# A change to a kernel

A Trainium2 kernel in raw Bass. Each change is traced through the code before it is run; then its result is given, and at the end why.

## The inputs

From the reference program:

~~~python
D_MODEL = 1024
BATCH = 1
SEQ = 512
DEPTH = 2
N_A_LAYERS = DEPTH // 2
N_B_LAYERS = DEPTH - N_A_LAYERS
PLE_DIM = 256
NORM_EPS = 1e-6
DN_HEADS = 8
DN_DK = 128
DN_DV = 128
DN_CONV = 4
DN_CHUNK = 64
DN_QK = DN_HEADS * DN_DK
DN_V = DN_HEADS * DN_DV
DN_IN = 2 * DN_QK + 2 * DN_V + 2 * DN_HEADS
DIL_CONFIGS = ((128, 1), (512, 4), (2048, 16))
N_ATT_GROUPS = len(DIL_CONFIGS)
HEAD_DIM = 128
Q_PER_GROUP = 4
KV_PER_GROUP = 2
Q_REP = Q_PER_GROUP // KV_PER_GROUP
ATT_BLOCK = 128
ALIBI_MAX = 8.0
Q_WIDTH = N_ATT_GROUPS * Q_PER_GROUP * HEAD_DIM
KV_WIDTH = N_ATT_GROUPS * 2 * KV_PER_GROUP * HEAD_DIM
ATT_OUT = Q_PER_GROUP * HEAD_DIM
MOE_GROUPS = 4
MOE_EXPERTS_PER_GROUP = 8
MOE_EXPERTS = MOE_GROUPS * MOE_EXPERTS_PER_GROUP
MOE_TOPK = 2
MOE_HIDDEN = 512
MOE_BLOCK = 128
kernel_name = 'yoco_deltanet_dilated_hmoe'
~~~

The reference program's inputs, by name, type and shape:

~~~text
x: float32 [1, 512, 1024]
p: float32 [2, 1, 512, 256]
a_norm: float32 [1, 1024]
a_w_in: float32 [1, 1024, 4112]
a_conv: float32 [1, 4, 3072]
a_A_log: float32 [1, 8]
a_dt_bias: float32 [1, 8]
a_o_norm: float32 [1, 128]
a_w_out: float32 [1, 1024, 1024]
kv_norm: float32 [1024]
w_kv: float32 [1024, 1536]
k_norm: float32 [3, 128]
b_norm: float32 [1, 1024]
b_w_q: float32 [1, 1024, 1536]
b_q_norm: float32 [1, 3, 128]
b_w_out: float32 [1, 512, 1024]
ffn_norm: float32 [2, 1024]
w_router_group: float32 [2, 1024, 4]
b_router_group: float32 [2, 4]
w_router_expert: float32 [2, 1024, 32]
b_router_expert: float32 [2, 32]
w1: float32 [2, 32, 1024, 512]
w3: float32 [2, 32, 1024, 512]
w2: float32 [2, 32, 512, 1024]
ple_norm: float32 [2, 1024]
w_ple_gate: float32 [2, 1024, 1024]
w_ple_proj: float32 [2, 256, 1024]
~~~

## The kernel

This version passes the check below. Parts that the changes do not touch are left out, as marked.

~~~python
from contextlib import ExitStack
import concourse.bass as bass
from concourse import mybir
import numpy as np
F32 = mybir.dt.float32
BF16 = mybir.dt.bfloat16
F32R = mybir.dt.float32r
I32 = mybir.dt.int32
ACT = mybir.ActivationFunctionType
ALU = mybir.AluOpType
AX = mybir.AxisListType
P = 128
D = 1024
SEQ = 512
NT = SEQ // P
# ... lines 16 to 19 left out
HEADS, DK = 8, 128
# ... lines 21 to 25 left out
EXPERTS = MG * ME
PAIRS = EXPERTS // 2
# ... lines 28 to 33 left out
RING = 6
def wait(eng, sem, value):
    if isinstance(value, int) and value <= 0:
        return
    eng.wait_ge(sem, value)
class Chain:
    def __init__(self, eng, sem, start=0):
        self.eng, self.sem, self.n, self.start = eng, sem, 0, start
# ... lines 42 to 50 left out
class Ring:
    def __init__(self, buf, landed):
        self.buf, self.landed = buf, landed
        self.free, self.takes = [None] * RING, [0] * RING
# ... lines 55 to 58 left out
    def arrived(self, pe, slot, i=0):
        pe.wait_ge(self.landed[slot], (self.takes[slot] + 1 + i) * 16)
    def taken(self, slot, sem, value):
        self.takes[slot] += 1
        self.free[slot] = (sem, value)
    def flat(self, slot, n=4096):
        return self.buf[:, slot, 0:n]
class Net:
    pass
def bcast(ap, axis, n):
    shape = list(ap.shape)
    shape.insert(axis, n)
    return ap.unsqueeze(axis).to_broadcast(shape)
PIECES, SLOTS_IN_RING = 6, 10
QUARTERS = 4
TURN = 5
GATE = 0
LOGITS, ODD = MG + EXPERTS, 64
def piece_slot(q, m):
    return (PIECES * q + m) % SLOTS_IN_RING, (PIECES * q + m) // SLOTS_IN_RING
# ... lines 79 to 81 left out
def slot_memory(k, slot):
    if slot < RING:
        return k.ring[:, slot, :]
    return k.ring2[:, slot - RING, :] if slot < RING + 2 else k.ring3[:, slot - RING - 2, :]
def pieces_in_slot(slot):
    return (PAIRS * PIECES - 1 - slot) // SLOTS_IN_RING + 1
def load_expert_pair(k, layer, pair, load):
    for m, w in enumerate((k.w1, k.w3, k.w2)):
        for half in range(2):
            load(2 * m + half, w[layer, half][bass.ds(pair, 1), :, :].rearrange("q p x -> (q p) x"))
def prefetch_experts(sp, k, layer, slots=range(RING)):
# ... lines 93 to 102 left out
def gate(k, layer, half):
# ... lines 104 to 107 left out
def embedded(k, layer, half):
    memory = (k.early_p, k.late_p)[half]
# ... lines 110 to 127 left out
def norm_scalar_rows(act, k, s, arrived=None, tiles=range(0, NT, 2)):
# ... lines 129 to 146 left out
def norm_vector_rows(dve, k, s, arrived=None, tiles=range(1, NT, 2)):
# ... lines 148 to 207 left out
PAIR = 2
def input_scalar(act, k, g):
# ... lines 210 to 218 left out
    for b in range(1, DC, 2):
        act.wait_ge(g.turned, b + 1)
        for c in chunks_of(b):
            last = act.activation(turned_into(k, b)[:, c % 2, :], turned_in(k, b)[:, c % 2, :], ACT.Copy,
                                  scale=k.g_a[:, c:c + 1])
# ... lines 224 to 246 left out
def turned_into(k, b):
    at = b // NT * PAIR * P
# ... lines 249 to 269 left out
        last = pe.matmul(k.bank[2 + j][part_of(j), :], k.w_ab[:, c, :], k.xnT[:, c, :], start=(c < PARTS),
                         stop=(c >= DC - PARTS), skip_group_check=True)
# ... lines 272 to 277 left out
        last = pe.matmul(k.bank[2][:, t * 2 * HEADS:(t + 1) * 2 * HEADS], k.by_gate[:, t * P:(t + 1) * P], k.folded[:, :],
                         start=True, stop=True)
    last.then_inc(g.ab, 1)
def gates_pool(pool, k, g):
    pool.memset(k.by_gate, 0.0).then_inc(g.cleared, 1)
    pool.wait_ge(g.consts, 32)
    first = k.ident[:, 0:2 * HEADS]
    for j in range(1, PARTS):
# ... lines 286 to 288 left out
        first = k.folded[:, :]
# ... lines 290 to 363 left out
     s.Z, s.Ts, s.kS, s.r, s.u, s.us, s.dS, s.St, s.o, s.osq, s.oss, s.ln_o, s.rn_o, s.og_step, s.og, s.low, s.olow, s.w_late) = (
# ... lines 365 to 393 left out
def delta(k, loads, following):
    g = gate_semaphores(k)
    done, added = k.sem("dn_done"), k.sem("dn_added")
    s = delta_semaphores(k)
    R = k.R
    bank = k.bank
# ... lines 400 to 408 left out
    low, high = slice(0, P // 2), slice(P // 2, P)
    sides = ((slice(0, P), slice(0, P)), (low, high))
    with nc_block(k) as block:
        @block.tensor
        def _(pe):
# ... lines 414 to 558 left out
            first = queries_keys(0)
# ... lines 560 to 590 left out
        def _(dve):
# ... lines 592 to 735 left out
        def _(act):
# ... lines 737 to 777 left out
            def root(h):
                act.wait_ge(s.oss, h + 1)
                act.activation(k.rnorm[:, 2, :], bank[2][:, :], ACT.Ln, bias=k.eps[:, 0:1],
                               scale=1.0 / DK).then_inc(s.ln_o, 1)
# ... lines 782 to 807 left out
        def _(pool):
# ... lines 809 to 815 left out
        def _(sp):
            per = P // BLOCK
            def weights(h, what):
                landed = (s.qk_landed, s.vz_landed)[what]
# ... lines 820 to 832 left out
            def scatter(group):
                sp.wait_ge(s.flipped, group + 1)
                for which, src in ((0, k.Tb), (1, k.Lb)):
                    for r in range(per):
# ... lines 837 to 839 left out
                        at = 64 * group + 16 * r
# ... lines 841 to 888 left out
    (s.proj, s.sq, s.sums, s.ln, s.rn, s.out, s.scaled, s.vproj, s.v, s.xh, s.xh_odd, s.xq, s.low) = (
        k.sem(f"{tag}_{name}") for name in
        ("proj", "sq", "sums", "ln", "rn", "out", "scaled", "vproj", "v", "xh", "xh_odd", "xq", "low"))
# ... lines 892 to 895 left out
     s.added) = (
# ... lines 897 to 909 left out
def root(act, k, s, n, bank):
# ... lines 911 to 915 left out
    act.activation(k.rnorm[:, n % 2, :], k.rnorm[:, n % 2, :], ACT.Exp, scale=-0.5).then_inc(s.rn, 1)
# ... lines 917 to 924 left out
        out, bank, rnorm = in_residues(out), residues(bank[:, :]), residues(rnorm)
    else:
        bank = bank[:, :]
    dve.scalar_tensor_tensor(out, bank, gain, rnorm, ALU.mult, ALU.mult).then_inc(s.out, 1)
class Keys:
# ... lines 930 to 936 left out
    def tensor(self, pe):
        k, s, bank = self.k, self.s, self.k.bank
        def sums(j):
            pe.wait_ge(s.low, j + 1)
# ... lines 941 to 986 left out
    def scalar(self, act):
        k, s, bank = self.k, self.s, self.k.bank
        act.activation(k.xn_last[:, HALF:], k.H[:, AHEAD, HALF:], ACT.Square, accum_out=k.ss[:, 0:1]).then_inc(s.ss, 1)
        act.wait_ge(s.var, 1)
        act.activation(k.std[:, AHEAD:NT], k.var[:, AHEAD:NT], ACT.Sqrt).then_inc(s.std, 1)
        act.wait_ge(s.rstd, 1)
        act.activation(k.xn_last[:, 0:HALF], k.H[:, AHEAD, 0:HALF], ACT.Copy, scale=k.rstd[:, AHEAD:NT]).then_inc(s.xn_odd, 1)
        act.wait_ge(s.turned, 2)
        for c in range(4):
            last = act.activation(k.xnT[:, 4 + c, AHEAD * P:], bank[7][:, c * P:(c + 1) * P], ACT.Copy,
                                  scale=k.g_kv[:, 4 + c:5 + c])
        last.then_inc(s.xnT_odd, 1)
        act.activation(k.xhT[:, 4:8, AHEAD * P:], bank[7][:, :].rearrange("p (c n) -> p c n", c=4),
                       ACT.Copy).then_inc(s.xh_odd, 1)
# ... lines 1001 to 1007 left out
        for c in range(DC):
            act.activation(k.xhT[:, c, :], k.xhT[:, c, :], ACT.Copy, scale=k.g_b[:, c:c + 1]).then_inc(s.xq, 1)
    def vector(self, dve):
        k, s, bank = self.k, self.s, self.k.bank
# ... lines 1012 to 1020 left out
        low = bank[6][:, :].rearrange("p (c n) -> p c n", c=4)
        dve.tensor_tensor(k.xnT[:, 0:4, AHEAD * P:], low, bcast(k.g_kv[:, 0:4], 2, P), ALU.mult).then_inc(s.xnT, 1)
        dve.tensor_copy(k.xhT[:, 0:4, AHEAD * P:], low).then_inc(s.xh, 1)
# ... lines 1024 to 1033 left out
def attention(k, preceding, load_out, following):
    kv, q, s = feature_semaphores(k, "kf"), feature_semaphores(k, "qf"), attend_semaphores(k)
    keys = Keys(k, kv)
    bank, R = k.bank, k.R
# ... lines 1038 to 1054 left out
    with nc_block(k) as block:
        @block.tensor
        def _(pe):
            def sums(n):
                pe.wait_ge(q.low, n + 1)
                wait(pe, q.ln, n)
# ... lines 1061 to 1079 left out
            def output(out, u, chunks, first, last):
                t, n = place(u)
                w = k.w_out_b
                for c in chunks:
                    ins = pe.matmul(out[:, :], k.aoT[:, c, t * P:(t + 1) * P], w[:, c, n * HALF:(n + 1) * HALF],
                                    start=(c == first), stop=(c == last), skip_group_check=True)
                    if c == last:
                        ins.then_inc(s.done, 1)
            def scores(b):
# ... lines 1089 to 1091 left out
                wait(pe, s.biased, 2 * b)
# ... lines 1093 to 1103 left out
            def combine(b):
# ... lines 1105 to 1108 left out
                wait(pe, s.out, b)
# ... lines 1110 to 1122 left out
            for b in range(-2, NB):
# ... lines 1124 to 1130 left out
                if unit >= 0:
# ... lines 1132 to 1137 left out
                    if unit >= 2:
                        pe.wait_ge(s.added, unit - 1)
# ... lines 1140 to 1150 left out
            for u in range(2 * NT):
                if u in (3, 4):
                    pe.wait_ge(s.added, EARLY_UNITS)
# ... lines 1154 to 1160 left out
        def _(dve):
# ... lines 1162 to 1186 left out
            def add(out_bank, u, times):
                t, n = place(u)
                out = k.H[:, t, n * HALF:(n + 1) * HALF]
                dve.wait_ge(s.done, times)
                if EARLY_UNITS < times <= 2 * EARLY_UNITS:
                    dve.wait_ge(s.added, u + 1)
                dve.tensor_tensor(out, out, out_bank[:, :], ALU.add).then_inc(s.added, 1)
# ... lines 1194 to 1199 left out
            for b in range(-2, NB):
                if 0 <= b + 1 < NB:
                    biased(b + 1)
                if b >= 0:
                    dve.wait_ge(s.turned, b + 1)
                    wait(dve, s.O, b)
# ... lines 1206 to 1218 left out
        def _(act):
# ... lines 1220 to 1229 left out
            for b in range(-2, NB):
                if b >= 0:
                    act.wait_ge(s.turned, b + 1)
                    wait(act, s.O, b)
                    act.activation(k.PTa, bank[TURNED][:, :], ACT.Copy).then_inc(s.PTa, 1)
# ... lines 1235 to 1238 left out
                if b >= 0:
                    act.wait_ge(s.O, b + 1)
                    act.activation(k.aoT[:, blocks[b][0], blocks[b][1]::4], bank[OUT][:, 0:P],
                                   ACT.Copy).then_inc(s.out, 1)
# ... lines 1243 to 1248 left out
        def _(pool):
# ... lines 1250 to 1254 left out
        def _(sp):
# ... lines 1256 to 1259 left out
def route_semaphores(k, layer):
    s = norm_semaphores(k, f"rt{layer}")
    (s.stored, s.tokens, s.logits, s.gdiff, s.gexp, s.ediff, s.eexp, s.chosen, s.ranks, s.most, s.steps, s.places,
     s.parts, s.extra, s.sums, s.cleared, s.both, s.even, s.odd, s.blank, s.p, s.product, s.kept) = (
        k.sem(f"rt{layer}_{name}") for name in
# ... lines 1265 to 1269 left out
        last = pe.matmul(out[:, :], memory.inputs[:, c, t * P:(t + 1) * P], memory.weights[:, c, :],
                         start=(c == 0), stop=(c == 1))
# ... lines 1272 to 1279 left out
def keep_half(act, k, s, tiles):
    for t in tiles:
        act.wait_ge(s.product, NT if t >= 2 else t + 1)
        act.activation(k.product[:, t, :], k.bank[product_bank(t)][:, :], ACT.Copy).then_inc(s.kept, 1)
EARLY_SECOND = 2
# ... lines 1285 to 1291 left out
def keep_second(act, k, s):
    act.wait_ge(s.parts, 1)
    for t in range(EARLY_SECOND):
        act.wait_ge(s.product, NT + t + 1)
        act.activation(k.y[:, t * HALF:(t + 1) * HALF], k.bank[early_bank(t)][:, :], ACT.Copy).then_inc(s.kept, 1)
# ... lines 1297 to 1300 left out
        last = pe.matmul(k.bank[c % 2][c % 2 * ODD:c % 2 * ODD + LOGITS, :], k.w_router[:, layer, c, :], k.xnT[:, c, :],
                         start=(c < 2), stop=(c >= DC - 2), skip_group_check=True)
# ... lines 1303 to 1318 left out
        last = pe.matmul(out, k.ones_b, k.M[:, u, :], start=(u == 0), stop=(u == NT - 1))
    last.then_inc(s.ranks, 1)
def route_scalar(act, k, s, layer):
# ... lines 1322 to 1329 left out
    for t in range(1, NT, 2):
        act.activation(k.xn[:, t, :], k.H[:, t, :], ACT.Copy, scale=k.rstd[:, t:t + 1]).then_inc(s.xn_odd, 1)
    act.wait_ge(s.sums, 1)
    act.wait_ge(s.cleared, 1)
    act.activation(k.by_expert[0:LOGITS, :], k.bank[0][0:LOGITS, :], ACT.Copy).then_inc(s.even, 1)
# ... lines 1335 to 1341 left out
def route_vector(dve, k, s, layer):
# ... lines 1343 to 1359 left out
    dve.tensor_copy(k.aux[:, :, :, 0:2], bcast(places, 2, PAIRS)).then_inc(s.places, 1)
# ... lines 1361 to 1367 left out
    dve.tensor_tensor(k.gd[:, :, :], gl, bcast(k.gm[:, :], 2, MG), ALU.subtract).then_inc(s.gdiff, 1)
# ... lines 1369 to 1386 left out
    dve.tensor_tensor(k.ed[:, :], k.m2[:, :], k.m1[:, :], ALU.subtract).then_inc(s.ediff, 1)
# ... lines 1388 to 1398 left out
def weigh_tokens(dve, k, s):
# ... lines 1400 to 1414 left out
    dve.tensor_tensor(parts[:, :, :, :, 2], weights, parts[:, :, :, :, 1], ALU.subtract).then_inc(s.parts, 1)
def count_passes(dve, k, s, layer):
# ... lines 1417 to 1421 left out
    dve.tensor_scalar(k.extra[:, layer:layer + 1], k.most_i[:, :], SLOTS.bit_length() - 1,
                      None, ALU.logical_shift_right).then_inc(s.extra, 1)
# ... lines 1424 to 1428 left out
def expert_semaphores(k, tag):
    s = Net()
    (s.slots, s.shift, s.ids, s.weighed, s.held, s.index, s.weight, s.weight_now, s.xg, s.xturned, s.xT, s.half0, s.half2,
     s.half4, s.h1, s.h3, s.silu, s.hidden, s.hidden_turned, s.hT, s.yps, s.high, s.low, s.Sb,
     s.spread, s.added, s.fetching, s.quarter, s.refilled) = (
         k.sem(f"{tag}_{name}") for name in
         ("slots", "shift", "ids", "weighed", "held", "index", "weight", "weight_now", "xg", "xturned", "xT", "half0", "half2",
          "half4", "h1", "h3", "silu", "hidden", "hidden_turned", "hT", "yps", "high", "low", "Sb",
          "spread", "added", "fetching", "quarter", "refilled"))
    s.last_landed = [k.sem(f"{tag}_last_landed{n}") for n in range(QUARTERS - 1)]
    return s
def build_slots(dve, k, s, pair, i, alone=False):
    if not alone:
        wait(dve, s.ids, i)
        wait(dve, s.weighed, i)
        wait(dve, s.shift, i)
# ... lines 1445 to 1449 left out
    dve.tensor_scalar(ranks, ranks, float(SLOTS), None, ALU.subtract).then_inc(s.shift, 1)
def identify_tokens(pe, k, s, pair, i, alone=False, bank=4):
    pe.wait_ge(s.slots, i + 1)
    if not alone and bank == 4:
        wait(pe, s.xT, 2 * i)
    for t in range(NT):
        last = pe.matmul(k.bank[bank][:, 0:2], k.slot1h[:, t, :],
                         k.aux[:, t, bass.ds(pair, 1), 0:2].rearrange("p q s -> p (q s)"),
                         start=(t == 0), stop=(t == NT - 1))
# ... lines 1459 to 1461 left out
        last = pe.matmul(k.bank[5][:, 0:6], k.slot1h[:, t, :],
                         k.aux[:, t, bass.ds(pair, 1), 2:8].rearrange("p q s -> p (q s)"),
                         start=(t == 0), stop=(t == NT - 1))
    last.then_inc(s.weighed, 1)
def place_slots(dve, k, s, pair, i, alone=False, bank=4):
# ... lines 1467 to 1470 left out
    if not alone:
        wait(dve, s.xg, 16 * i)
# ... lines 1473 to 1477 left out
        last = dve.tensor_reduce(k.slot_weight[half, bass.ds(pair, 1)], k.bank[5][half, 3 * e:3 * e + 3], AX.X, ALU.add)
    last.then_inc(s.weight, 1)
def fetch_rows(pool, k, s, layer, i, alone=False):
    pool.wait_ge(s.index, i + 1)
    if not alone:
        wait(pool, s.xturned, 2 * i)
    pool.sem_inc(s.fetching, 1)
    pool.indirect_dma_start(
        out=k.xg[:, :], out_offset=None, in_=k.rows[layer][:, :],
        in_offset=bass.IndirectOffsetOnAxis(ap=k.index[:, 0:1], axis=0),
        bounds_check=SEQ - 1, oob_is_err=False).then_inc(s.xg, 16)
# ... lines 1489 to 1495 left out
        last = pe.transpose(k.bank[4 + half][:, c * P:(c + 1) * P], k.xg[:, 4 * half + c::DC], k.ident)
# ... lines 1497 to 1503 left out
def hidden(dve, k, s, i):
    dve.wait_ge(s.silu, i + 1)
    dve.wait_ge(s.h3, i + 1)
    dve.tensor_tensor(k.h[:, :], k.h[:, :], k.bank[1][:, :], ALU.mult).then_inc(s.hidden, 1)
def parts_of(k, n):
    return [part[:, n * HALF:(n + 1) * HALF] for part in (k.high, k.low)]
def mark_tokens(dve, k, s, pair, i, alone=False):
    if not alone:
        wait(dve, s.high, 2 * i)
        wait(dve, s.spread, 8 * i)
    dve.wait_ge(s.weight, i + 1)
# ... lines 1515 to 1522 stand in the diff
                                 ALU.subtract).then_inc(s.low, 1)
def add_results(dve, k, s, i, js):
    for j in js:
        n, t = j // NT, j % NT
        dve.wait_ge(s.spread, 8 * i + j + 1)
        out = k.H[:, t, n * HALF:(n + 1) * HALF]
        dve.tensor_tensor(out, out, k.bank[6 + j % 2][:, :], ALU.add).then_inc(s.added, 1)
# ... lines 1530 to 1549 stand in the diff
def spread(pe, k, s, i, js, alone=False):
    for j in js:
        n, t = j // NT, j % NT
        if j == js[0]:
            pe.wait_ge(s.Sb, i + 1)
            pe.wait_ge(s.low, 2 * i + n + 1)
        if not alone or j >= 2:
            wait(pe, s.added, 8 * i + j - 1)
        for m, part in enumerate(parts_of(k, n)):
            last = pe.matmul(k.bank[6 + j % 2][:, :], k.Sb[:, t * P:(t + 1) * P], part, start=(m == 0), stop=(m == 1))
        last.then_inc(s.spread, 1)
def expert_up(pe, k, m, half, memory, out, done, arrived, each=None):
    if arrived:
        arrived(2 * m + half)
    w = memory(2 * m + half).rearrange("p (c e n) -> p c e n", e=2, c=DC // 2)
    for c in range(DC // 2):
        at = half * DC // 2 + c
        for e in range(2):
            last = pe.matmul(out[e * SLOTS:(e + 1) * SLOTS, :], k.xT[:, at, e * SLOTS:(e + 1) * SLOTS], w[:, c, e, :],
                             start=(at == 0), stop=(at == DC - 1))
        if each and c < DC // 2 - 1:
            last.then_inc(each, 1)
    last.then_inc(done, 1)
def expert_turn(pe, k, s, i):
    pe.wait_ge(s.hidden, i + 1)
    for c in range(FC):
        last = pe.transpose(k.bank[0][:, c * P:(c + 1) * P], k.h[:, c::FC], k.ident)
    last.then_inc(s.hidden_turned, 1)
def expert_down(pe, k, s, i, memory, arrived, alone=False):
    pe.wait_ge(s.hT, i + 1)
    if not alone:
        wait(pe, s.low, 2 * i)
    for c in range(FC):
        slot = 4 + c // 2
        if arrived and c % 2 == 0:
            arrived(slot)
        for n in range(2):
            last = down_product(pe, k, memory(slot), c, n)
            if c == FC - 1:
                last.then_inc(s.yps, 1)
        if c == 1:
            last.then_inc(s.half4, 1)
def down_product(pe, k, piece, c, n):
    w = quarter(piece, c % 2 * 2 + n).rearrange("p (e n) -> p e n", e=2)
    for e in range(2):
        last = pe.matmul(k.bank[2 + n][e * SLOTS:(e + 1) * SLOTS, :], k.hT[:, c, e * SLOTS:(e + 1) * SLOTS], w[:, e, :],
# ... lines 1596 to 1630 stand in the diff
SECOND_IDS = 7
def experts_tensor(pe, k, s, r, layer):
    R = k.R
    landed = landed_counts(k, layer)
    def pair(j, q, first=False, second=False, last=False):
        i = TURN * j + q
        memory = lambda m: slot_memory(k, piece_slot(q, m)[0])
        def arrived(m):
            if second and m == 4:
                pe.wait_ge(s.refilled, 16 * (QUARTERS - 1))
            slot, time = piece_slot(q, m)
            sem, base = landed[slot]
            pe.wait_ge(sem, j * (16 * TURN * PIECES // SLOTS_IN_RING) + (base + 16 * (time + 1)))
        if not (last or first):
# ... lines 1645 to 1647 left out
        expert_up(pe, k, 0, 0, memory, k.bank[0], s.half0, arrived, s.quarter if first else None)
        pe.wait_ge(s.xT, 2 * i + 2)
        if first:
            identify_weights(pe, k, s, i + 1, i + 1)
        expert_up(pe, k, 0, 1, memory, k.bank[0], s.h1, arrived)
        if first:
            pe.wait_ge(r.extra, 1)
            pe.wait_ge(r.kept, NT + EARLY_SECOND)
        else:
            spread(pe, k, s, i - 1, (0, 1))
        expert_up(pe, k, 1, 0, memory, k.bank[1], s.half2, arrived)
        if not first:
            spread(pe, k, s, i - 1, (2, 3))
        expert_up(pe, k, 1, 1, memory, k.bank[1], s.h3, arrived)
        if not first:
            spread(pe, k, s, i - 1, (4, 5))
        if not last:
            turn_rows(pe, k, s, i + 1, 0)
        expert_turn(pe, k, s, i)
        if not first:
# ... lines 1668 to 1674 stand in the diff
    early_second(pe, k, r)
    pe.wait_ge(r.parts, 1)
    identify_weights(pe, k, s, 0, 0)
    turn_rows(pe, k, s, 0, 0)
    turn_rows(pe, k, s, 0, 1)
    pe.wait_ge(r.kept, 3)
    identify_tokens(pe, k, s, 1, 1, bank=SECOND_IDS)
    turns = PAIRS // TURN
    for q in range(TURN):
        pair(0, q, first=(q == 0), second=(q == 1))
    with pe.Fori(1, turns) as j:
# ... lines 1686 to 1694 stand in the diff
            place_slots(dve, k, s, i + 1, i + 1)
        if not last:
            weigh_slots(dve, k, s, i + 1, i + 1)
        if not first:
            add_results(dve, k, s, i - 1, range(4))
        hidden(dve, k, s, i)
        if not first:
            add_results(dve, k, s, i - 1, (4, 5))
        if not last:
            evacuate_rows(dve, k, s, layer, i + 1, 0)
        if not first:
            add_results(dve, k, s, i - 1, (6, 7))
        mark_tokens(dve, k, s, i, i)
        if not last:
            evacuate_rows(dve, k, s, layer, i + 1, 1)
        if not (last or second_last):
# ... lines 1711 to 1721 stand in the diff
    weigh_tokens(dve, k, r)
    weigh_slots(dve, k, s, 0, 0)
    build_slots(dve, k, s, 1, 1)
    evacuate_rows(dve, k, s, layer, 0, 0)
    evacuate_rows(dve, k, s, layer, 0, 1)
    place_slots(dve, k, s, 1, 1, bank=SECOND_IDS)
    dve.wait_ge(r.tokens, 16)
    pair(0, first=True)
    with dve.Fori(1, PAIRS - 2) as i:
        pair(i)
# ... lines 1732 to 1740 stand in the diff
    fetch_rows(pool, k, s, layer, 0)
    with pool.Fori(1, PAIRS) as i:
        fetch_rows(pool, k, s, layer, i)
def ended(s, n):
    i, m = n // PIECES, n % PIECES
    return s.frees[m], (i + 1) * (2 if m == PIECES - 1 else 1)
def experts_loads(sp, k, s, r, layer):
    landed = [sem for sem, _ in landed_counts(k, layer)]
    def refill_first(m, src):
        if m == 4:
            slot = piece_slot(1, m)[0]
            for n in range(QUARTERS):
                if n < QUARTERS - 1:
                    sp.wait_ge(s.quarter, n + 1)
                else:
                    sp.wait_ge(*ended(s, 0))
                sp.dma_start(quarter(slot_memory(k, slot), n), quarter(src, n)).then_inc(
                    s.refilled if n < QUARTERS - 1 else landed[slot], 16)
    def load_last(m, src):
        if m == PIECES - 1:
            slot = piece_slot(0, m)[0]
            sem, count = ended(s, PAIRS * PIECES - 1 - SLOTS_IN_RING)
            sp.wait_ge(sem, count)
            for at, (c, n) in enumerate(LAST_ORDER):
                which = c % 2 * 2 + n
                sp.dma_start(quarter(slot_memory(k, slot), which), quarter(src, which)).then_inc(
                    s.last_landed[at] if at < QUARTERS - 1 else landed[slot], 16)
    def load_of(j, q, pieces=range(PIECES)):
        def load(m, src):
            if m not in pieces:
                return
            slot = piece_slot(q, m)[0]
            n = PIECES * q + m
            if j is not None and n >= SLOTS_IN_RING:
                sem, count = ended(s, n - SLOTS_IN_RING)
                sp.wait_ge(sem, j * (TURN * (2 if sem is s.yps else 1)) + count)
            elif j is not None:
                sem, count = ended(s, TURN * PIECES + n - SLOTS_IN_RING)
                sp.wait_ge(sem, (j - 1) * (TURN * (2 if sem is s.yps else 1)) + count)
            elif n >= SLOTS_IN_RING:
                sp.wait_ge(*ended(s, n - SLOTS_IN_RING))
            sp.dma_start(slot_memory(k, slot), src).then_inc(landed[slot], 16)
# ... lines 1783 to 1785 left out
    load_expert_pair(k, layer, 1, load_of(None, 1, (1,)))
    sp.wait_ge(r.logits, 1)
    sp.wait_ge(s.xg, 16)
    load_expert_pair(k, layer, 1, load_of(None, 1, (0,)))
    load_expert_pair(k, layer, 1, refill_first)
    load_expert_pair(k, layer, 1, load_of(None, 1, (5,)))
    for q in range(2, TURN):
        load_expert_pair(k, layer, q, load_of(None, q))
    with sp.Fori(1, PAIRS // TURN) as j:
        for q in range(TURN):
            load_expert_pair(k, layer, TURN * j + q, load_of(j, q))
# ... lines 1797 to 1806 stand in the diff
        if first:
# ... lines 1808 to 1852 stand in the diff
        from_p(pe, k, k.late_p, k.bank[4 + t], t)
AHEAD = NT - 1
def rows_ahead(k, t):
    return (k.xg[:, :], k.xT[:, :, :].rearrange("p c n -> p (c n)"), k.y[:, :])[t]
def turn_ahead(pe, k, a, chunks):
# ... lines 1858 to 1866 left out
def ahead_scalar(act, k, s, a, j):
    t = j // 2
    if j % 2 and t < AHEAD:
        if t == AHEAD - 1:
            load_sqrt_table(act, k)
        act.wait_ge(s.sum, j + 1)
        act.activation(rows_ahead(k, t), k.H[:, t, :], ACT.Square, accum_out=k.ss[:, t:t + 1]).then_inc(a.ss, 1)
        if t == AHEAD - 1:
            act.wait_ge(a.var, 1)
            act.activation(k.std[:, 0:AHEAD], k.var[:, 0:AHEAD], ACT.Sqrt).then_inc(a.std, 1)
            act.wait_ge(a.rstd, 1)
            act.activation(rows_ahead(k, 1), k.H[:, 1, :], ACT.Copy, scale=k.rstd[:, 1:2]).then_inc(a.xn_odd, 1)
            act.activation(k.scrap[:, :], k.eps, ACT.Sigmoid)
    if j == 2 * AHEAD:
        act.wait_ge(s.sum, j + 1)
        act.activation(k.product[:, 0, :], k.H[:, AHEAD, 0:HALF], ACT.Square, accum_out=k.ss[:, AHEAD:NT]).then_inc(a.ss, 1)
        for c in range(1, DC, 2):
            act.wait_ge(a.turned, c + 1)
            act.activation(k.xhT[:, c, 0:AHEAD * P], k.bank[2 + c % 4][:, 0:AHEAD * P], ACT.Copy).then_inc(a.xnT_odd, 1)
            act.wait_ge(a.xnT_odd, c // 2 + 1)
            act.activation(k.xnT[:, c, 0:AHEAD * P], k.xhT[:, c, 0:AHEAD * P], ACT.Copy, scale=k.g_kv[:, c:c + 1])
def ahead_vector(dve, k, s, a, j):
# ... lines 1889 to 1896 left out
    if j == 2 * AHEAD:
        for c in range(0, DC, 2):
            dve.wait_ge(a.turned, c + 1)
            dve.tensor_copy(k.xhT[:, c, 0:AHEAD * P], k.bank[2 + c % 4][:, 0:AHEAD * P]).then_inc(a.xnT, 1)
            dve.wait_ge(a.xnT, c // 2 + 1)
# ... lines 1902 to 1908 stand in the diff
        if j == 0:
            pe.wait_ge(s.gates, 16)
            norm_chunk(pe, s, DC - 4)
        elif j == 1:
            R.arrived(pe, GATE)
        else:
            pe.wait_ge(s.prod, j - 1)
        w = (k.ring3[:, 0, :], R.flat(GATE))[n].rearrange("p (c n) -> p c n", c=DC)
# ... lines 1917 to 1923 left out
        last.then_inc(s.gate, 1)
        if a and j == 2 * AHEAD:
            turn_ahead(pe, k, a, range(DC // 2))
    R.taken(GATE, s.gate, 2 * NT)
def embed_scalar(act, k, s, a, layer):
# ... lines 1929 to 1931 left out
    for j in range(2 * NT):
        act.wait_ge(s.gate, j + 1)
        if j >= 2:
            act.wait_ge(s.sum, j - 1)
        act.activation(k.sg[:, j % 2, :], k.bank[j % 2][:, :], ACT.Sigmoid,
                       scale=k.rstd[:, j // 2:j // 2 + 1]).then_inc(s.sig, 1)
# ... lines 1938 to 1941 left out
def embed_vector(dve, k, s, r, a, layer):
    for c in range(0, DC, 2):
        raw_chunk_vector(dve, k, s, c, k.g_ple[:, layer, :], 4)
    dve.wait_ge(r.kept, NT + EARLY_SECOND)
    for j in range(2 * NT):
        t, n = j // 2, j % 2
        dve.wait_ge(s.sig, j + 1)
        early = k.y[:, t * HALF:(t + 1) * HALF] if t < EARLY_SECOND else None
        product = k.product[:, t, :] if n == 0 else k.bank[4 + t][:, :] if early is None else early
        dve.tensor_tensor(k.sg[:, j % 2, :], k.sg[:, j % 2, :], product, ALU.mult).then_inc(s.prod, 1)
        dve.wait_ge(s.prod, j + 1)
        out = k.H[:, t, n * HALF:(n + 1) * HALF]
        dve.tensor_tensor(out, out, k.sg[:, j % 2, :], ALU.add).then_inc(s.sum, 1)
        if a:
            ahead_vector(dve, k, s, a, j)
def feed_forward(k, layer, following):
# ... lines 1958 to 1992 stand in the diff
            embed_vector(dve, k, e, r, a, layer)
        @block.scalar
# ... lines 1995 to 2002 stand in the diff
                squares_scalar(act, k, e, t)
            deviation(act, k, e)
            embed_scalar(act, k, e, a, layer)
        @block.gpsimd
# ... lines 2007 to 2013 stand in the diff
                sp.dma_start(slot_memory(k, slot), src).then_inc(m.landed, 16)
            for dst, src in embedded(k, layer, 0):
                sp.dma_start(dst, src).then_inc(r.p, 16)
            sp.dma_start(k.early_second_p.weights, w_proj_half(k, layer, 1)).then_inc(r.p, 16)
            experts_loads(sp, k, s, r, layer)
            sp.wait_ge(*ended(s, PAIRS * PIECES - 7))
            for dst, src in embedded(k, layer, 1):
                sp.dma_start(dst, src).then_inc(e.p, 16)
            sp.wait_ge(*ended(s, PAIRS * PIECES - 8))
# ... lines 2023 to 2029 stand in the diff
                following(sp)
            else:
                for t in range(NT):
                    sp.wait_ge(e.sum, 2 * (t + 1))
                    sp.dma_start(k.out_t[:, t, :], k.H[:, t, :]).then_inc(k.s_out, 16)
# ... lines 2035 to 2045 left out
CONSTS = (("ident", P), ("ones", P), ("iota", SLOTS), ("first", EXPERTS), ("eps", 1), ("place", 2 * NT))
TRIANGLES = (("before", P), ("upto", P))
def host_constants():
    i = np.arange(P)
    t = {
        "ident": np.eye(P),
        "ones": np.ones((P, P)),
        "before": (i[:, None] < i[None, :]),
# ... lines 2054 to 2068 left out
def build(nc, t, out):
    with ExitStack() as ctx:
# ... lines 2071 to 2073 left out
        def sb(name, shape, dt=F32):
# ... lines 2075 to 2078 left out
        def sem(name):
            k.sems.append(nc.alloc_semaphore(name=name))
            return k.sems[-1]
        k.sem = sem
        k.bank = [ctx.enter_context(nc.psum_tensor(f"bank{i}", [P, HALF], F32)) for i in range(8)]
# ... lines 2084 to 2101 left out
        k.ident, k.ones, k.iota, k.first, k.eps, k.place = (
            k.consts[:, int(end) - n:int(end)] for (_, n), end in zip(CONSTS, ends))
# ... lines 2104 to 2118 left out
        k.extra = sb("extra", [P, 2], I32)
        k.s_out = k.sem("stored")
        k.R = Ring(k.ring, [k.sem(f"landed{i}") for i in range(RING)])
        k.landed_more = [k.sem(f"landed_more{i}") for i in range(SLOTS_IN_RING - RING)]
# ... lines 2123 to 2229 left out
        def load_first_query(sp):
            sp.dma_start(*group(t["b_w_q"][0], 0, 0)).then_inc(k.R.landed[0], 16)
        for layer in range(2):
# ... lines 2233 to 2252 left out
                k.weight_now = sb("weight_now", [P, 1])
# ... lines 2254 to 2259 left out
                k.Sb = sb("Sb", [P, SEQ], F32R)
                with phase():
                    early_weights = sb("early_weights", [P, 2, HALF])
                k.high, k.low = (sb(name, [P, D], F32R) for name in ("high", "low"))
# ... lines 2264 to 2339 left out
~~~

## The check

Each version is built for the chip and then run in the instruction-level simulator with its race detector on. The run must end, and the outputs must be finite and agree with the reference within bounds. A version can fail by a data race, a semaphore race, a deadlock, NaN or inf, wrong values, a read of memory that it has not written, or a refusal by the build. The simulator fills memory that was never written with NaN and refuses most reads of bytes that still belong to an earlier tile.

## Change 1, to the kernel above

~~~diff
--- before.py
+++ after.py
@@ -1515,8 +1515,8 @@
     dve.tensor_scalar(k.weight_now[:, :], k.slot_weight[:, bass.ds(pair, 1)], 1.0, None,
                       ALU.mult).then_inc(s.weight_now, 1)
     dve.tensor_scalar(k.Sb[:, :], k.token[:, :], k.held[:, bass.ds(pair, 1)], None, ALU.is_equal).then_inc(s.Sb, 1)
-def split_results(dve, k, s, i, ns=range(2)):
-    for n in ns:
+def split_results(dve, k, s, i):
+    for n in range(2):
         high, low = parts_of(k, n)
         dve.wait_ge(s.high, 2 * i + n + 1)
         dve.scalar_tensor_tensor(low, k.bank[2 + n][:, :], k.weight_now[:, 0:1], high, ALU.mult,
@@ -1530,20 +1530,24 @@
 def last_bank(j):
     return (0, 1, 2, 5, 3, 0, 1, 2)[j]
 LAST_BEFORE = {5: 1, 6: 2, 7: 3}
-def add_last(dve, k, s, i, js):
+def split_last(dve, k, last, n):
+    high, low = parts_of(k, n)
+    dve.wait_ge(last.high, n + 1)
+    dve.scalar_tensor_tensor(low, k.bank[2 + n][:, :], k.weight_now[:, 0:1], high, ALU.mult, ALU.subtract).then_inc(last.low, 1)
+def add_last(dve, k, s, js):
     for j in js:
         n, t = j // NT, j % NT
-        dve.wait_ge(s.spread, 8 * i + j + 1)
+        dve.wait_ge(s.spread, j + 1)
         out = k.H[:, t, n * HALF:(n + 1) * HALF]
         dve.tensor_tensor(out, out, k.bank[last_bank(j)][:, :], ALU.add).then_inc(s.added, 1)
-def spread_last(pe, k, s, i):
-    pe.wait_ge(s.Sb, i + 1)
+def spread_last(pe, k, s, marked):
+    pe.wait_ge(*marked)
     for j in range(2 * NT):
         n, t = j // NT, j % NT
         if t == 0:
-            pe.wait_ge(s.low, 2 * i + n + 1)
+            pe.wait_ge(s.low, n + 1)
         if j in LAST_BEFORE:
-            pe.wait_ge(s.added, 8 * i + LAST_BEFORE[j])
+            pe.wait_ge(s.added, LAST_BEFORE[j])
         for q, part in enumerate(parts_of(k, n)):
             last = pe.matmul(k.bank[last_bank(j)][:, :], k.Sb[:, t * P:(t + 1) * P], part, start=(q == 0), stop=(q == 1))
         last.then_inc(s.spread, 1)
@@ -1596,35 +1600,58 @@
                          start=(c == 0), stop=(c == FC - 1), skip_group_check=True)
     return last
 LAST_ORDER = ((2, 0), (3, 0), (2, 1), (3, 1))
-def expert_down_last(pe, k, s, i, memory, arrived):
-    pe.wait_ge(s.hT, i + 1)
-    wait(pe, s.low, 2 * i)
+def last_pieces_arrived(pe, k, s, layer):
+    landed = landed_counts(k, layer)
+    for m in (4, 5):
+        slot, time = piece_slot(0, m)
+        sem, base = landed[slot]
+        pe.wait_ge(sem, PAIRS // TURN * (16 * TURN * PIECES // SLOTS_IN_RING) + base + 16 * (time + 1))
+        for at in range(QUARTERS - 1):
+            if m == 5:
+                pe.wait_ge(s.last_landed[at], 16)
+def expert_down_last(pe, k, s, last_s, layer):
+    landed = landed_counts(k, layer)
+    def arrived(m):
+        slot, time = piece_slot(0, m)
+        sem, base = landed[slot]
+        pe.wait_ge(sem, PAIRS // TURN * (16 * TURN * PIECES // SLOTS_IN_RING) + base + 16 * (time + 1))
+    pe.wait_ge(s.hT, PAIRS)
+    pe.wait_ge(s.low, 2 * (PAIRS - 1))
     arrived(4)
     for c in range(2):
         for n in range(2):
-            last = down_product(pe, k, memory(4), c, n)
-    last.then_inc(s.half4, 1)
+            last = down_product(pe, k, slot_memory(k, 4), c, n)
+    last.then_inc(last_s.half4, 1)
     for at, (c, n) in enumerate(LAST_ORDER):
         if at < QUARTERS - 1:
             pe.wait_ge(s.last_landed[at], 16)
         else:
             arrived(5)
-        last = down_product(pe, k, memory(5), c, n)
+        last = down_product(pe, k, slot_memory(k, 5), c, n)
         if c == FC - 1:
-            last.then_inc(s.yps, 1)
-def expert_scalar(act, k, s, i, alone=False):
-    before = (lambda sem, value: None) if alone else (lambda sem, value: wait(act, sem, value))
+            last.then_inc(last_s.yps, 1)
+def activate_hidden(act, k, s, i, alone=False):
     act.wait_ge(s.h1, i + 1)
-    before(s.hidden_turned, i)
+    if not alone:
+        wait(act, s.hidden_turned, i)
     act.activation(k.h[:, :], k.bank[0][:, :], ACT.Silu).then_inc(s.silu, 1)
     act.wait_ge(s.hidden_turned, i + 1)
     act.activation(k.hT[:, :, :], k.bank[0][:, :].rearrange("p (c n) -> p c n", c=FC), ACT.Copy).then_inc(s.hT, 1)
+def scale_results(act, k, s, i, alone=False):
     act.wait_ge(s.weight_now, i + 1)
-    before(s.low, 2 * i)
-    before(s.spread, 8 * i)
+    if not alone:
+        wait(act, s.low, 2 * i)
+        wait(act, s.spread, 8 * i)
     for n in range(2):
         act.wait_ge(s.yps, 2 * i + n + 1)
         act.activation(parts_of(k, n)[0], k.bank[2 + n][:, :], ACT.Copy, scale=k.weight_now[:, 0:1]).then_inc(s.high, 1)
+def scale_last(act, k, s, last):
+    act.wait_ge(s.weight_now, PAIRS)
+    act.wait_ge(s.low, 2 * (PAIRS - 1))
+    act.wait_ge(s.spread, 8 * (PAIRS - 1))
+    for n in range(2):
+        act.wait_ge(last.yps, n + 1)
+        act.activation(parts_of(k, n)[0], k.bank[2 + n][:, :], ACT.Copy, scale=k.weight_now[:, 0:1]).then_inc(last.high, 1)
 def landed_counts(k, layer):
     return [(k.R.landed[slot], 16 * k.R.takes[slot]) for slot in range(RING)] + [
         (k.landed_more[n], layer * 16 * pieces_in_slot(RING + n)) for n in range(SLOTS_IN_RING - RING)]
@@ -1668,7 +1695,8 @@
             spread(pe, k, s, i - 1, (6, 7))
         if not last:
             turn_rows(pe, k, s, i + 1, 1)
-        (expert_down_last if last else expert_down)(pe, k, s, i, memory, arrived)
+        if not last:
+            expert_down(pe, k, s, i, memory, arrived)
     pe.wait_ge(r.places, 1)
     identify_tokens(pe, k, s, 0, 0)
     first_half(pe, k, r, (3,))
@@ -1686,9 +1714,6 @@
         for q in range(TURN):
             pair(j, q)
     pair(turns, 0, last=True)
-    for slot in range(RING):
-        R.takes[slot] += pieces_in_slot(slot)
-        R.free[slot] = ended(s, SLOTS_IN_RING * (pieces_in_slot(slot) - 1) + slot)
 def experts_vector(dve, k, s, r, layer):
     def pair(i, first=False, second_last=False, last=False):
         if not (first or last):
@@ -1711,11 +1736,6 @@
             build_slots(dve, k, s, i + 2, i + 2)
         if not last:
             split_results(dve, k, s, i)
-            return
-        split_results(dve, k, s, i, (0,))
-        add_last(dve, k, s, i, (0,))
-        split_results(dve, k, s, i, (1,))
-        add_last(dve, k, s, i, range(1, 2 * NT))
     build_slots(dve, k, s, 0, 0)
     place_slots(dve, k, s, 0, 0)
     count_passes(dve, k, r, layer)
@@ -1732,9 +1752,12 @@
     pair(PAIRS - 2, second_last=True)
     pair(PAIRS - 1, last=True)
 def experts_scalar(act, k, s):
-    expert_scalar(act, k, s, 0)
-    with act.Fori(1, PAIRS) as i:
-        expert_scalar(act, k, s, i)
+    activate_hidden(act, k, s, 0)
+    scale_results(act, k, s, 0)
+    with act.Fori(1, PAIRS - 1) as i:
+        activate_hidden(act, k, s, i)
+        scale_results(act, k, s, i)
+    activate_hidden(act, k, s, PAIRS - 1)
 def experts_fetch(pool, k, s, r, layer):
     pool.wait_ge(r.stored, 16 * NT)
     pool.wait_ge(r.blank, 1)
@@ -1797,10 +1820,15 @@
     load_expert_pair(k, layer, PAIRS - 1, load_of(PAIRS // TURN, 0, range(PIECES - 1)))
     load_expert_pair(k, layer, PAIRS - 1, load_last)
 def more_semaphores(k, layer):
-    s = expert_semaphores(k, f"my{layer}")
+    s = Net()
     s.landed, s.done, s.reloaded = (k.sem(f"my{layer}_{name}") for name in ("landed", "done", "reloaded"))
     return s
-def more_experts(eng, k, s, r, layer, body, first=None, then=None):
+def last_semaphores(k, layer):
+    s = Net()
+    s.half4, s.yps, s.high, s.low, s.spread, s.added = (
+        k.sem(f"ml{layer}_{name}") for name in ("half4", "yps", "high", "low", "spread", "added"))
+    return s
+def more_experts(eng, k, m, r, layer, body, first=None, then=None):
     eng.wait_ge(r.extra, 1)
     extra = eng.value_load(k.extra[0:1, layer:layer + 1], min_val=0, max_val=SEQ // SLOTS - 1)
     with eng.If(extra > 0):
@@ -1808,45 +1836,50 @@
             first()
         with eng.Fori(0, extra) as p:
             with eng.Fori(0, PAIRS) as pair:
-                i = p * PAIRS + pair
-                eng.wait_ge(s.done, i + 1)
-                body(i, pair)
+                n = p * PAIRS + pair
+                eng.wait_ge(m.done, n + 1)
+                body(n, PAIRS + n, pair)
         if then:
-            eng.wait_ge(s.done, extra * PAIRS + 1)
+            eng.wait_ge(m.done, extra * PAIRS + 1)
             then()
-def more_tensor(pe, k, s, i, pair):
+def more_tensor(pe, k, s, m, n, i, pair):
+    memory = lambda piece: slot_memory(k, piece)
+    expert_down(pe, k, s, i - 1, memory, None, alone=True)
+    spread(pe, k, s, i - 1, range(NT), alone=True)
+    spread(pe, k, s, i - 1, range(NT, 2 * NT), alone=True)
     identify_tokens(pe, k, s, pair, i, alone=True)
     identify_weights(pe, k, s, pair, i)
     turn_rows(pe, k, s, i, 0)
     turn_rows(pe, k, s, i, 1)
-    pe.wait_ge(s.landed, (i + 1) * (16 * RING))
+    pe.wait_ge(m.landed, (n + 1) * (16 * RING))
     pe.wait_ge(s.xT, 2 * i + 2)
-    memory = lambda m: slot_memory(k, m)
     expert_up(pe, k, 0, 0, memory, k.bank[0], s.half0, None)
     expert_up(pe, k, 0, 1, memory, k.bank[0], s.h1, None)
     expert_up(pe, k, 1, 0, memory, k.bank[1], s.half2, None)
     expert_up(pe, k, 1, 1, memory, k.bank[1], s.h3, None)
     expert_turn(pe, k, s, i)
-    expert_down(pe, k, s, i, memory, None, alone=True)
-    spread(pe, k, s, i, range(NT), alone=True)
-    spread(pe, k, s, i, range(NT, 2 * NT), alone=True)
-def more_vector(dve, k, s, layer, i, pair):
+def more_vector(dve, k, s, m, layer, i, pair):
+    split_results(dve, k, s, i - 1)
+    add_results(dve, k, s, i - 1, range(2 * NT))
+    dve.wait_ge(s.shift, i)
     build_slots(dve, k, s, pair, i, alone=True)
     place_slots(dve, k, s, pair, i, alone=True)
     weigh_slots(dve, k, s, pair, i)
     evacuate_rows(dve, k, s, layer, i, 0)
     evacuate_rows(dve, k, s, layer, i, 1)
+    hidden(dve, k, s, i)
     mark_tokens(dve, k, s, pair, i, alone=True)
-    hidden(dve, k, s, i)
-    split_results(dve, k, s, i)
-    add_results(dve, k, s, i, range(2 * NT))
     dve.wait_ge(s.shift, i + 1)
-    dve.wait_ge(s.added, 8 * i + 8)
-    dve.sem_inc(s.done, 1)
+    dve.wait_ge(s.Sb, i + 1)
+    dve.wait_ge(s.hT, i + 1)
+    dve.sem_inc(m.done, 1)
+def more_scalar(act, k, s, i):
+    scale_results(act, k, s, i - 1, alone=True)
+    activate_hidden(act, k, s, i, alone=True)
 def embed_semaphores(k, layer):
     s = norm_semaphores(k, f"pe{layer}")
-    (s.gate, s.sig, s.prod, s.sum, s.p, s.gates, s.settled) = (
-        k.sem(f"pe{layer}_{name}") for name in ("gate", "sig", "prod", "sum", "p", "gates", "settled"))
+    (s.gate, s.sig, s.prod, s.sum, s.p, s.gates) = (
+        k.sem(f"pe{layer}_{name}") for name in ("gate", "sig", "prod", "sum", "p", "gates"))
     return s
 def second_half(pe, k, tiles):
     for t in tiles:
@@ -1902,7 +1935,6 @@
             dve.tensor_scalar(k.xnT[:, c, 0:AHEAD * P], k.xhT[:, c, 0:AHEAD * P], k.g_kv[:, c:c + 1], None, ALU.mult)
 def embed_tensor(pe, k, s, a):
     R = k.R
-    pe.wait_ge(s.settled, 1)
     turn_residual(pe, k, s, 4)
     for j in range(2 * NT):
         t, n = j // 2, j % 2
@@ -1958,35 +1990,47 @@
     r = route_semaphores(k, layer)
     s = expert_semaphores(k, f"mx{layer}")
     m = more_semaphores(k, layer)
+    last = last_semaphores(k, layer)
+    R = k.R
     e = embed_semaphores(k, layer)
     a = norm_semaphores(k, "ahead") if layer == 0 else None
     s.frees = (s.half0, s.h1, s.half2, s.h3, s.half4, s.yps)
-    settled = [(s.added, 8 * (PAIRS - 1) + NT + t + 1) for t in range(NT)]
+    settled = [(last.added, NT + t + 1) for t in range(NT)]
     by_scalar, by_vector = (0, 1, 2), (3,)
     with nc_block(k) as block:
         @block.tensor
         def _(pe):
             route_tensor(pe, k, r, layer)
             experts_tensor(pe, k, s, r, layer)
-            s.gate_landed = (k.R.landed[GATE], (k.R.takes[GATE] + 1) * 16)
+            s.gate_landed = (R.landed[GATE], (R.takes[GATE] + pieces_in_slot(GATE) + 1) * 16)
+            more_experts(pe, k, m, r, layer, lambda n, i, pair: more_tensor(pe, k, s, m, n, i, pair),
+                         first=lambda: last_pieces_arrived(pe, k, s, layer), then=lambda: pe.wait_ge(m.reloaded, 16))
+            expert_down_last(pe, k, s, last, layer)
+            for slot in range(RING):
+                R.takes[slot] += pieces_in_slot(slot)
+                R.free[slot] = ended(s, SLOTS_IN_RING * (pieces_in_slot(slot) - 1) + slot)
+            R.free[4], R.free[5] = (last.half4, 1), (last.yps, 2)
             pe.wait_ge(s.added, 8 * (PAIRS - 1))
-            spread_last(pe, k, s, PAIRS - 1)
+            spread_last(pe, k, last, (s.Sb, PAIRS))
             pe.wait_ge(e.p, 16 * 2)
             second_half(pe, k, range(EARLY_SECOND, NT))
-            def again():
-                pe.wait_ge(m.reloaded, 16)
-                second_half(pe, k, range(EARLY_SECOND, NT))
-            more_experts(pe, k, m, r, layer, lambda i, pair: more_tensor(pe, k, m, i, pair), then=again)
+            pe.wait_ge(last.added, 2 * NT)
             embed_tensor(pe, k, e, a)
         @block.vector
         def _(dve):
             route_vector(dve, k, r, layer)
             experts_vector(dve, k, s, r, layer)
-            dve.wait_ge(s.added, 8 * PAIRS)
-            dve.sem_inc(m.done, 1)
-            more_experts(dve, k, m, r, layer, lambda i, pair: more_vector(dve, k, m, layer, i, pair))
-            dve.sem_inc(e.settled, 1)
+            def ready():
+                dve.wait_ge(s.Sb, PAIRS)
+                dve.wait_ge(s.hT, PAIRS)
+                dve.sem_inc(m.done, 1)
+            more_experts(dve, k, m, r, layer, lambda n, i, pair: more_vector(dve, k, s, m, layer, i, pair), first=ready)
+            split_last(dve, k, last, 0)
+            add_last(dve, k, last, (0,))
+            split_last(dve, k, last, 1)
+            add_last(dve, k, last, range(1, 2 * NT))
             for t in by_vector:
+                dve.wait_ge(*settled[t])
                 squares_vector(dve, k, e, t)
             variance(dve, k, e, len(by_scalar), len(by_vector))
             inverse_deviation(dve, k, e)
@@ -1995,8 +2039,8 @@
         def _(act):
             route_scalar(act, k, r, layer)
             experts_scalar(act, k, s)
-            more_experts(act, k, m, r, layer, lambda i, pair: expert_scalar(act, k, m, i, alone=True),
-                         then=lambda: act.activation(k.h[:, 0:1], k.eps, ACT.Sqrt))
+            more_experts(act, k, m, r, layer, lambda n, i, pair: more_scalar(act, k, s, i))
+            scale_last(act, k, s, last)
             load_sqrt_table(act, k)
             for t in by_scalar:
                 act.wait_ge(*settled[t])
@@ -2007,7 +2051,7 @@
         def _(pool):
             route_pool(pool, k, r)
             experts_fetch(pool, k, s, r, layer)
-            more_experts(pool, k, m, r, layer, lambda i, pair: fetch_rows(pool, k, m, layer, i, alone=True))
+            more_experts(pool, k, m, r, layer, lambda n, i, pair: fetch_rows(pool, k, s, layer, i, alone=True))
         @block.sync
         def _(sp):
             def more(slot, src):
@@ -2023,7 +2067,10 @@
             sp.dma_start(*gate(k, layer, 0)).then_inc(e.gates, 16)
             sp.wait_ge(*ended(s, (PAIRS - 1) * PIECES + GATE))
             sp.dma_start(*gate(k, layer, 1)).then_inc(k.R.landed[GATE], 16)
-            more_experts(sp, k, m, r, layer, lambda i, pair: load_expert_pair(k, layer, pair, more),
+            def load_more(n, i, pair):
+                sp.wait_ge(s.yps, 2 * i)
+                load_expert_pair(k, layer, pair, more)
+            more_experts(sp, k, m, r, layer, load_more,
                          first=lambda: sp.wait_ge(*s.gate_landed),
                          then=lambda: sp.dma_start(*gate(k, layer, 1)).then_inc(m.reloaded, 16))
             if following:
~~~

### Trace

1. The hunks, in the diff's order.
- `split_results` loses `ns`. `split_last` is new and uses `last.high`, `last.low`, banks 2 and 3 and `weight_now`. `add_last` and `spread_last` now count from zero on the new net.
- `expert_down_last` takes its counts from `PAIRS` and increments `last.half4` and `last.yps`. `last_pieces_arrived` is new.
- `expert_scalar` becomes `activate_hidden`, `scale_results` and `scale_last`.
- The last pair in `experts_tensor`, `experts_vector` and `experts_scalar` stops before the down product. The `R.takes` and `R.free` update moves.
- `more_semaphores` keeps three semaphores, and `last_semaphores` adds six.
- `more_experts` passes `(n, PAIRS + n, pair)`. The extra passes do pair i-1's down half, then pair i's up half, on `s`.
- `e.settled` goes, and `feed_forward` is rewired.

2. Constants. `EXPERTS` is 32, so `PAIRS` is 16; `TURN` is 5, so `turns` is 3 and the last pair is i=15. `piece_slot(0, m)` is slot m, time 0. `pieces_in_slot(4)` is 91//10+1 = 10, `pieces_in_slot(5)` is 90//10+1 = 10.

3. Landing counts. `arrived(4)` waits for 3·48 + base + 16 = base + 160, the tenth load of slot 4. The old `arrived` with j=3 gave the same number. Base holds `R.takes`, which is now updated after `expert_down_last` is traced, so both new readers see the old base. `gate_landed` becomes `takes + pieces_in_slot(GATE) + 1`, the eleventh load of slot 0, as before. Consistent.

4. With extra = 0, PE. After `expert_turn(15)`, `expert_down_last` waits `s.hT` ≥ 16 and `s.low` ≥ 30. `split_results(14)` on the vector engine raises low to 30 at the end of its pair 14, so banks 2 and 3 are free. `s.hT` reaches 16 through `activate_hidden(act, k, s, PAIRS - 1)`. The order (2,0),(3,0),(2,1),(3,1) raises `last.yps` to 1 and then 2. No deadlock here.

5. Does ACT have weights and a free `high`? `scale_last` waits `s.weight_now` ≥ 16 (from `mark_tokens(15)`), `s.low` ≥ 30 and `s.spread` ≥ 120 (pair 14's eight spreads). Then `last.yps` releases each half. `split_last` waits `last.high`; its bank read and its `weight_now` read are ordered through ACT's waits. Low's earlier reader, spread 14, was met by `add_results(14)` on the same queue. Closed.

6. `spread_last` banks are 0,1,2,5,3,0,1,2.
- Bank 0: ACT's `hT` copy is covered by `s.hT` ≥ 16. Bank 1: `hidden(15)` precedes that copy through the transposes.
- Bank 2 at j=2: `last.low` ≥ 1 covers `split_last(0)`, itself after ACT's read. Bank 5: `s.xT` ≥ 32 was met before the up products. Bank 3 at j=4 waits `last.low` ≥ 2.
- Reuse at j=5,6,7 waits `last.added` ≥ 1,2,3, the adds of j=0,1,2.
So no PSUM collision, whose danger the Trainium skill's PSUM page describes, appears.

7. `second_half` writes banks 6 and 7. `pe.wait_ge(s.added, 8 * (PAIRS - 1))` stands before it and meets pair 14's last adds. `embed_tensor` lost its settled wait, but `pe.wait_ge(last.added, 2 * NT)` precedes it, covering the residual and banks 0 to 5. ACT and DVE squares wait `last.added` ≥ 4+t+1; j = t and j = 4+t are both done then. Closed.

8. Can SP now wait for an increment that never comes? With extra = 0, `s.half4` ends at 15 and `s.yps` at 30. Printed waits: `ended(s, 89)` is yps 30, `ended(s, 88)` is half4 15, `ended(s, 85)` is h1 15, and the gate load is half0 16. `R.free[4]` and `R.free[5]` are replaced by `(last.half4, 1)` and `(last.yps, 2)`, both reached. Slots 0 to 3 use half0, h1, half2, h3 at 16, all reached. No hang.

9. With extra > 0, first trip n=0, i=16. DVE's `ready` waits Sb 16 and hT 16 and sets `m.done` to 1. PE waits for slots 4 and 5, then runs `expert_down(15)`: yps reaches 32. ACT's `scale_results(15)` raises high to 32; DVE's split raises low to 32; spread and added reach 128. Then `build_slots` gives slots 17, and place, fetch (`s.xg` 272) and turn follow. SP loads six pieces after yps ≥ 32, and PE's up products wait `m.landed` ≥ 96. ACT's `activate_hidden(16)` follows its own scale, whose yps wait frees `hT`. DVE's `hidden` then meets silu 17 and h3 17. The circle closes without a cycle.

10. The `alone` skips: do they lose an order? `mark_tokens(16)` omits high ≥ 32 and spread ≥ 128, but `split_results(15)` and `add_results(15)` waited for both on DVE just before. `spread(15)` at j=0,1 omits the added wait; the adds of pair 14 sit before Sb 16, hence before `m.done`. Overwriting `k.h` is covered by hT in `m.done`. `build_slots` is preceded by shift ≥ 16. The insides of `turn_rows`, `evacuate_rows` and `identify_weights` are partly left out; their counts advance once or twice per pair from 16 pairs, matching i = 16.

11. A middle trip n=1, i=17: `m.done` ≥ 2 came after shift 17, Sb 17, hT 17. SP waits yps 34, set by `expert_down(16)`, so slots 4 and 5 are not overwritten while in use. Last trip n=16·extra-1: its w2 stays in slots 4 and 5 for `expert_down_last`.

12. After the loop, `expert_down_last`'s waits at 16 are stale, but PE's `then` first waits `m.done` ≥ 16·extra+1. ACT has no `then`; its stale `weight_now` ≥ 16 is backed by `last.yps`, which PE issues only after that `m.done`, after `mark_tokens` of the final pair. SP also has the wait, so the gate reload and later prefetches follow the last up products. PE waits `m.reloaded` before reading the gate. `second_half` now runs after the extra passes, so banks 6 and 7 are not spoiled.

13. Resources. Per layer six semaphores and no buffers are added; 32 expert semaphores and `settled` go. Operands keep their old engines and memories. `activate_hidden`, `scale_results` and `split_results` callers all match the new signatures, and the bodies take three arguments as passed.

14. Weighing: no fault follows from the printed lines. The riskiest access is SP's reload of slots 4 and 5 in extra passes while the previous pair's down product still needs them; `sp.wait_ge(s.yps, 2 * i)` closes it. The remaining doubt lies in unprinted helper waits. The forecast is a pass.

Verdict before the run: it passes the check (chance of passing: 82 in 100).

### Result

The version passed the check.

## Why change 1 passed

A near version failed with a data race:

~~~text
RaceCondition: Single-core race (core 0)
READ(H_2) without proper synchronization with prior op WRITE(H_2) which is DVE instruction #766, but this READ is only synchronized with DVE instructions through #765.
Prior Instruction I-5625 : DVE TensorTensor wait:S[ml0_spread]>=4 out=[dt.float32@H_2_set+3072:[[4096, 128], [1, 512]]] in=[dt.float32@H_2_set+3072:[[4096, 128], [1, 512]], dt.float32@bank5_set:[[512, 128], [1, 512]]] op=AluOpType.add  update:S[ml0_added]++1
[cut]
~~~

From that version to this one:

~~~diff
--- before.py
+++ after.py
@@ -2031,4 +2031,5 @@
             add_last(dve, k, last, range(1, 2 * NT))
             for t in by_vector:
+                dve.wait_ge(*settled[t])
                 squares_vector(dve, k, e, t)
             variance(dve, k, e, len(by_scalar), len(by_vector))
~~~

The easiest place to break was the vector engine's own square of row tile 3. `by_vector` is `(3,)`, and `add_last` writes H tile 3 at j=3 and j=7 on that same queue just before `squares_vector`. The change removes `dve.wait_ge(s.added, 8 * PAIRS)`, which stood between these adds and the squares. The new `dve.wait_ge(*settled[t])` does that work: `settled[3]` is `(last.added, 8)`, so all eight adds are counted before the read.

The near version differs only by that line. Its message names a DVE add that waits `S[ml0_spread]>=4`, reads bank5 and writes H at 3072: that is j=3, since `last_bank(3)` is 5 and 3·1024 = 3072. The reader is not named; it is likely `squares_vector`. "Only through #765" fits the code: j=7's spread waits `last.added` ≥ 3, and the DVE waits that spread, which orders the first three adds and no more.

The rule comes from the message, and the VectorE page agrees: issue order on the Vector queue does not make a read after a write safe. A chip run was not run. The other risk, the reload of slots 4 and 5 in extra passes, is held by `sp.wait_ge(s.yps, 2 * i)`.

The trace in hindsight. Step 7 decided it: "ACT and DVE squares wait `last.added` ≥ 4+t+1" gives 8 for tile 3, the line whose absence raced. It did not say that the DVE needs this wait against its own adds, and step 14 ranked the reload of slots 4 and 5 as riskier, a place the near version's run says nothing about.

One detail is false. Step 6 says that `s.xT` ≥ 32 was met before the up products, but in `pair` the line `pe.wait_ge(s.xT, 2 * i + 2)` stands after the first `expert_up` call. It still stands before `spread_last`, so the conclusion about bank 5 holds. Recounted: 3·48+16 = 160, spread 120 and 128, `xg` 272, `landed` 96, 32 expert semaphores.

Step 10 rested in part on left-out lines of `turn_rows`, `evacuate_rows` and `identify_weights`. The pass settles the doubt of step 14 about unprinted waits for the path simulated; whether that run had extra above 0 is not printed.

To carry over. When a change moves the final adds and removes a wait on their counter, check that each later read of the sum on the same Vector queue still comes behind a wait that counts the adds into the bytes it reads, or an explicit drain, here `last.added` ≥ 8 for row tile 3.
